# A change to a kernel

A Trainium2 kernel in raw Bass. Each change is traced through the code before it is run; then its result is given, and at the end why.

## The inputs

From the reference program:

~~~python
D_MODEL = 1024
BATCH = 1
SEQ = 256
DEPTH = 2
N_MIXERS = 2
N_CONV_LAYERS = (DEPTH + 1) // 2
N_ATTN_LAYERS = DEPTH // 2
N_HEADS = 16
HEAD_DIM = D_MODEL // N_HEADS
MOBA_BLOCK = 256
MOBA_TOP_K = 3
Q_CHUNK = 64
CONV_WIDTH = 31
D_FF = 4 * D_MODEL
N_MOD = 6
EPS = 1e-6
GRID_W = 64
CTX_LEN = 256
CHUNK = 128
A_WIDTH = 2 * D_MODEL
A_GROUPS = 8
A_GW = A_WIDTH // A_GROUPS
HEAD_DIM_2 = 64
N_HEADS_2 = D_MODEL // HEAD_DIM_2
N_KV_HEADS = N_HEADS_2 // 4
GQA_GROUP = N_HEADS_2 // N_KV_HEADS
B_WIDTH = N_HEADS_2 * HEAD_DIM_2
KV_WIDTH = N_KV_HEADS * HEAD_DIM_2
WINDOW = 128
ATT_BLOCK = 128
BAND = ATT_BLOCK + 2 * WINDOW
ROPE_AXIS_DIM = HEAD_DIM_2 // 2
ROPE_BASE = 10000.0
LN_EPS = 1e-5
NEG_INF = -1e30
_drawn_inputs = setup_inputs
def setup_inputs(seed=0):
    out = dict(first_inputs(seed))
    for name, value in second_inputs(seed + 1).items():
        if name != "x":
            out[name + "_2"] = value
    return out
def setup_inputs(seed=0):
    import zlib
    import numpy as np
    out = dict(_drawn_inputs(seed))
    spreads = {}
    factors = {'conv_b_in': 8.0,
     'conv_dw_b': 7.645,
     'conv_ln_b': 8.0,
     'conv_b_out': 8.0,
     'attn_q_norm_g': 8.0,
     'attn_k_norm_g': 6.382,
     'ctx_2': 8.0,
     'c_ctx_2': 4.108,
     'ada_b_2': 8.0,
     'ln_b_2': 4.027,
     'a_ln_g_2': 8.0,
     'a_ln_b_2': 8.0,
     'a_b_s_2': 8.0,
     'b_w_in_2': 2.703,
     'b_sink_2': 64.0,
     'b_w_out_2': 2.768}
    for name, (base, spread) in spreads.items():
        noise = np.random.default_rng([zlib.crc32(name.encode()), seed]).standard_normal(out[name].shape)
        drawn = base * np.exp(spread * noise) if base else spread * noise
        out[name] = __import__('jax').numpy.asarray(drawn.astype(out[name].dtype))
    for name, factor in factors.items():
        out[name] = (out[name] * factor).astype(out[name].dtype)
    return out
~~~

## The kernel

This version passes the check below. Parts that the changes do not touch are left out, as marked.

~~~python
import math
from contextlib import ExitStack
import numpy as np
import concourse.bass as bass
from concourse import mybir
P = 128
D = 1024
KT = D // P
T = 256
UC = 256
UNIT = KT * UC
RING = 4
SPLITS = 2
PAIRS = 3
# ... lines 15 to 36 left out
UNITS = []
for j in range(4):
    UNITS += [("conv_a", j), ("conv_g", j)]
CONV_OUT = len(UNITS)
# ... lines 41 to 57 left out
MIX_B = len(UNITS)
# ... lines 59 to 62 left out
NW = len(UNITS)
# ... lines 64 to 171 left out
RS_PAIR = {1: (CONV_OUT + 1) % PAIRS, 5: (MIX_B + 1) % PAIRS, 7: (NW + 1) % PAIRS}
# ... lines 173 to 185 left out
CONST = {}
# ... lines 187 to 199 left out
def build(nc, stream, first_in, cols_in, cond_in, const_in, x_in, ctx_in, ws_in, bs_in, out):
    with ExitStack() as ctx:
        def sb(name, shape, dt=F32):
            return ctx.enter_context(nc.sbuf_tensor(name, shape, dt))
        def sem(name):
            return ctx.enter_context(nc.semaphore(name))
# ... lines 206 to 213 left out
        HT = sb("HT", [P, KT * T])
# ... lines 215 to 236 left out
        token_rs = sb("token_rs", [P, 2])
        token_d = sb("token_d", [P, 2, 2])
        sm = sb("sm", [P, 3, 12])
        prod = ctx.enter_context(nc.psum_tensor("prod", [P, PAIRS, 1024], F32))
        misc = ctx.enter_context(nc.psum_tensor("misc", [P, 2, 512], F32))
# ... lines 242 to 247 left out
        first_mu, rest = rows[:, 0, :], rows[:, 1, :]
# ... lines 249 to 252 left out
        ones = con[:, CONST["ones"]:CONST["ones"] + P]
# ... lines 254 to 280 left out
        ROPED = [(Q[:, 2 * j:2 * j + 2, :], Q_hi[:, 2 * j:2 * j + 2, :], Q_lo[:, 2 * j:2 * j + 2, :])
# ... lines 282 to 285 left out
        H = HT[:, :].rearrange("p (k t) -> p k t", k=KT)
# ... lines 287 to 343 left out
        centred = sem("centred")
# ... lines 345 to 355 left out
        var_prep = sem("var_prep")
# ... lines 357 to 431 left out
        def pair(w):
            return prod[:, w % PAIRS, :]
        def conv_bank(j):
            if j == 3:
                return tiles(CONV_OUT - 1, T)
            bank = prod[:, 2, 0:2 * T] if j == 2 else misc[:, j, :]
# ... lines 438 to 447 left out
        def value_bank(c, t):
            if c % 2:
                return prod[:, 1, 512 * t:512 * (t + 1)] if t < 2 else misc[:, t - 2, :]
            return prod[:, 2 if t < 2 else 0, 512 * (t % 2):512 * (t % 2 + 1)]
# ... lines 452 to 454 left out
        def score_pair(p):
            return prod[:, 0 if p % 2 else 2, :]
# ... lines 457 to 460 left out
        def _(sp):
# ... lines 462 to 507 left out
            for k in range(0, KT, 2):
                sp.wait_ge(h_final, k + 2)
                sp.dma_start(out[:, k:k + 2, :], H[:, k:k + 2, :]).then_inc(out_stored, 16)
            sp.wait_ge(out_stored, 16 * (KT // 2))
        @block.scalar
        def _(act):
# ... lines 514 to 521 left out
            def squares(n, src, dst, ready, tiles_=range(KT)):
                for k in tiles_:
                    ready(k)
                    A(dst[:, k, :], src[:, k, :], ACT.Square).then_inc(sq_ready, 1)
            def rstd(n):
                _, var, rs, _ = stat_rows(n)
                if n in BY_TOKEN:
                    var = rs = token_rs[:, :]
                if n not in (2, 3, 4) and n not in FIRST_MEAN:
                    nc.scalar.preload_act_table(ACT.Sqrt)
                act.wait_ge(var_prep, VAR_DONE[n])
                A(rs, var, ACT.Sqrt).then_inc(rstd_ready, 1)
            def square_pairs(n, src, which):
                for k in which:
                    act.wait_ge(centred, 8 * LN_INDEX[n] + k + 2)
                    A(H[:, k:k + 2, :], src[:, k:k + 2, :], ACT.Square).then_inc(sq_ready, 2)
            def biased_hi(n, s, bias, src=H, c=0, first=None, which=range(KT)):
                first = 8 * n if first is None else first
                for k in which:
                    act.wait_ge(h_scaled, first + k + 1)
                    A(XH[:, k, c:c + T], src[:, k, :], ACT.Identity, bias=bias(k))\
                        .then_inc(acts_hi, 1)
            def modulated_hi(m, src, c, which):
                for k in which:
                    A(XH[:, k, c:c + T], src[:, k, :], ACT.Identity, bias=mod2[:, 0, m, k:k + 1],
# ... lines 547 to 584 left out
            def drain(w):
# ... lines 586 to 605 left out
                elif kind == "conv_out":
                    j = u[1]
                    act.wait_ge(mod_step, MOD_DONE[2])
                    if j < 2:
                        act.wait_ge(drained["dve"], DRAINED[CONV_OUT - 1][1])
# ... lines 611 to 631 left out
                elif kind in ("q", "k"):
                    j = u[1]
                    dst, sq = (Q, H) if kind == "q" else (K1, C)
# ... lines 635 to 681 left out
                if n in (2, 3, 4):
                    squares(n, X, H, lambda k: act.wait_ge(x_updated, LAST_XU[n] + k + 1),
# ... lines 684 to 693 left out
            def attention_1(a, b):
                for p in range(a, b):
                    if 5 <= p < KT + 5:
                        k = p - 5
                        act.wait_ge(alibi_out, k + 1)
                        A(XH[:, k, 0:T], misc[:, k % 2, 0:T], ACT.Copy).then_inc(acts_hi, 1)
# ... lines 700 to 709 left out
                    if 2 <= p < KT + 2:
                        h = p - 2
                        act.wait_ge(alibi_turned, 2 * h + 1)
                        A(PT1[0][:, h % 2, :], prod[:, 1, 0:3 * P], ACT.Copy).then_inc(alibi_copied_act, 1)
# ... lines 714 to 717 left out
            def roped_tiles_hi(a, b):
                for n in range(a, b):
                    src, hi, _ = ROPED[n]
                    act.wait_ge(roped, 3 * (n + 1))
                    A(hi, src, ACT.Copy).then_inc(roped_hi, 1)
            def copy_turned(h):
                for off in range(2):
                    act.wait_ge(pair_turned, 2 * h + off + 1)
                    A(PT2[:, off, h % 2, :], prod[:, 1, 512 * off:512 * (off + 1)], ACT.Copy)\
                        .then_inc(pair_copied, 1)
            def attention_2(a, b):
                for p in range(a, b):
                    if p == 2:
                        roped_tiles_hi(4, 5)
                    if p >= 6 and p % 2 == 0:
                        k = (p - 6) // 2
                        act.wait_ge(o_gated, k + 1)
                        A(XH[:, k, 0:T], H[:, k, :], ACT.Copy).then_inc(acts_hi, 1)
# ... lines 736 to 748 left out
            def boundary(n):
# ... lines 750 to 754 left out
                elif n == CONV_OUT:
                    nc.scalar.preload_act_table(ACT.Sqrt)
                    square_pairs(1, CV, (0, 2, 4))
                    squares(1, CV, H, lambda k: act.wait_ge(centred, k + 1), (6, 7))
                    rstd(1)
                    for k in range(KT + 1):
                        if k < KT:
                            act.wait_ge(h_scaled, 8 + k + 1)
                            A(TS[:, k, :], H[:, k, :], ACT.Silu, bias=cl("conv_ln_b", k))\
# ... lines 764 to 769 left out
                elif n == MIX_A:
                    act.wait_ge(row_sums, 1)
                    act.wait_ge(f_lo, 32)
                    A(RSB, misc[:, :, :].rearrange("p a (b c) -> p (a b) c", c=P), ACT.Copy)\
# ... lines 774 to 776 left out
                elif n == MIX_B:
                    squares(5, X, H, lambda k: act.wait_ge(x_updated, XU_A + 28 + k - 5), (6, 7))
                    rstd(5)
                    biased_hi(5, 8, lambda k: shift3[:, 0, k:k + 1], H, 0, 56)
# ... lines 781 to 791 left out
            squares(0, X, H, lambda k: None)
            rstd(0)
            nc.scalar.preload_act_table(ACT.Sigmoid)
            for q in range(4):
                act.wait_ge(h_scaled, 2 * q + 2)
                act.wait_ge(mod_step, 3 * (q + 1))
                for k in (2 * q, 2 * q + 1):
                    A(H[:, k, :], H[:, k, :], ACT.Identity, bias=mod1[:, 0, k:k + 1],
                      scale=mod1[:, 1, k:k + 1]).then_inc(h_ready, 1)
                act.wait_ge(h_ready, 2 * q + 2)
                A(XH[:, 2 * q:2 * q + 2, 0:T], H[:, 2 * q:2 * q + 2, :], ACT.Copy).then_inc(acts_hi, 2)
            split_hi(FIRST_UNITS)
            for s in range(FIRST_UNITS, NW + 2):
# ... lines 805 to 814 left out
                if s == CONV_OUT + 1:
                    shift_copies(3, (1, 2))
                    split_hi(CONV_OUT)
                    shift_copies(3, (3,))
                    conv_copy(1)
                if s == MIX_B:
                    act.wait_ge(groups_summed, 1)
                    A(groups_5, misc[:, 0, T:2 * T], ACT.Copy, scale=1.0 / CHANS).then_inc(groups_copied, 1)
                if FIRST_UNITS < s < NW and s not in AHEAD and s not in BEHIND and s != CONV_OUT:
                    split_hi(s)
                if s in (MIX_B + 2, MIX_B + 4):
                    c = T if s == MIX_B + 2 else 0
                    act.wait_ge(groups_summed, 2 if s == MIX_B + 2 else 3)
                    A(groups_6, misc[:, 1, c:c + T], ACT.Copy, scale=1.0 / CHANS).then_inc(groups_copied, 1)
# ... lines 829 to 878 left out
            squares(7, X, H, lambda k: act.wait_ge(x_updated, XU_B + k + 1), (6, 7))
            rstd(7)
            for k in range(KT):
                act.wait_ge(h_scaled, 72 + k + 1)
                A(H[:, k, :], H[:, k, :], ACT.Identity, bias=cl("ln_b_2", 8 + k)).then_inc(h_final, 1)
# ... lines 884 to 916 left out
        def _(dve):
            vec = nc.vector
            stt, ts, tt = vec.scalar_tensor_tensor, vec.tensor_scalar, vec.tensor_tensor
# ... lines 920 to 937 left out
            def dots(n, pieces=(0, 1)):
# ... lines 939 to 944 left out
                for i in pieces:
                    k = 2 * quarter + i
                    w = places[PLACE[n]][:, i * D:(i + 1) * D]
                    if block_no == 2:
                        vec.tensor_tensor_reduce(scrap, w, cond[:, 0, :], 1.0, 0.0, ALU.mult, ALU.add,
                                                 got[:, 0, k:k + 1]).then_inc(dot_done, 1)
                        dve.wait_ge(dot_done, count_dots())
                        ins = vec.tensor_tensor_reduce(w, w, cond[:, 1, :], 1.0, 0.0, ALU.mult, ALU.add,
                                                       got[:, 1, k:k + 1])
                    else:
                        ins = vec.tensor_tensor_reduce(w, w, cond[:, 0, :], 1.0, 0.0, ALU.mult, ALU.add,
# ... lines 956 to 966 left out
            def first_dots(part, q):
                i = FIRST_CHUNKS.index((part, q))
                for k in (2 * q, 2 * q + 1):
# ... lines 970 to 972 left out
                    ins = vec.tensor_tensor_reduce(w, w, cond[:, 0, :], 1.0, 0.0, ALU.mult, ALU.add,
# ... lines 974 to 978 left out
                if part == 1:
                    step(stt(out=m, in0=dot[:, 1, 0, 2 * q:2 * q + 2], scalar=1.0, in1=b, op0=ALU.add, op1=ALU.add))
                    dve.wait_ge(mod_step, count["mod"])
                    step(tt(m, m, cl("mix_g", 2 * q, 2), ALU.mult))
                else:
                    step(tt(m, dot[:, 0, 0, 2 * q:2 * q + 2], b, ALU.add))
            def add_first_squares():
                dve.wait_ge(sq_ready, KT)
                tt(H[:, 0:4, :], H[:, 0:4, :], H[:, 4:8, :], ALU.add).then_inc(first_added, 1)
                dve.wait_ge(first_added, 1)
                tt(H[:, 0:2, :], H[:, 0:2, :], H[:, 2:4, :], ALU.add).then_inc(first_added, 1)
            def scale_first():
                dve.wait_ge(rstd_spread, 1)
                for k in range(0, KT, 2):
                    tt(H[:, k:k + 2, :], X[:, k:k + 2, :], rs_row(0).unsqueeze(1).broadcast_to([P, 2, T]),
                       ALU.mult).then_inc(h_scaled, 2)
            def first_lo(q):
                dve.wait_ge(acts_hi, 2 * q + 2)
                tt(XL[:, 2 * q:2 * q + 2, 0:T], H[:, 2 * q:2 * q + 2, :],
                   XH[:, 2 * q:2 * q + 2, 0:T].bitcast(F32), ALU.subtract).then_inc(acts_lo, 2)
            def finish_vector(vi):
                block_no, layer, part = VECTORS[vi]
                dve.wait_ge(unit_consumed, consumed(LAST_CHUNK[vi]))
                if block_no == 1:
# ... lines 1003 to 1005 left out
                    if part in (1, 4):
                        step(stt(out=m, in0=got, scalar=1.0, in1=b, op0=ALU.add, op1=ALU.add))
                        dve.wait_ge(mod_step, count["mod"])
                        step(tt(m, m, cl("mix_g" if part == 1 else "mlp_g", 8 * layer, 8), ALU.mult))
                    else:
                        step(tt(m, got, b, ALU.add))
# ... lines 1012 to 1014 left out
                else:
                    for i in range(2):
                        got = dot[:, vi % 2, i, :]
                        b = cl("ada_b_2", 8 * (3 * layer + part), 8)
                        step(stt(out=mod2[:, 3 * layer + part, i, :], in0=got,
                                 scalar=1.0 if part == 1 else 0.0, in1=b, op0=ALU.add, op1=ALU.add))
                    if (layer, part) == (1, 1):
# ... lines 1022 to 1027 left out
                        for i in range(2):
                            step(tt(shift3[:, i, :], shift3[:, i, :], mod2[:, 3, i, :], ALU.add))
# ... lines 1030 to 1035 left out
            def centre(n, src):
# ... lines 1037 to 1039 left out
                ts(mu, bank[:, T:2 * T], 1.0 / D, None, ALU.mult).then_inc(mean_ready, 1)
                dve.wait_ge(mean_ready, m + 1)
                for k in range(KT):
                    tt(src[:, k, :], src[:, k, :], mu, ALU.subtract).then_inc(centred, 1)
            def take_first_mean(n, src, count):
                dve.wait_ge(first_summed, FIRST_INDEX[n] + 1)
                ts(first_mu, misc[:, 0, T:2 * T], 1.0 / (P * FIRST_MEAN[n]), None, ALU.mult).then_inc(mean_ready, 1)
                dve.wait_ge(mean_ready, LN_INDEX[n] + 1)
                for k in range(0, count, 2):
                    tt(src[:, k:k + 2, :], src[:, k:k + 2, :], first_mu.unsqueeze(1).broadcast_to([P, 2, T]),
                       ALU.subtract).then_inc(centred, 2)
            def add_squares(n, which):
                got = 3 * FIRST_INDEX[n]
                for i in which:
                    if i > 0:
                        dve.wait_ge(squares_added, got + i)
                    dve.wait_ge(sq_ready, 8 * n + (4, 6, 7)[i])
                    a, b = ((0, 2), (0, 2), (0, 1))[i]
                    c = (2, 4, 6)[i]
                    tt(H[:, a:b, :], H[:, a:b, :], H[:, c:c + b - a, :], ALU.add).then_inc(squares_added, 1)
            def take_rest_mean(n, src, eps):
                m = FIRST_INDEX[n]
                off = misc[:, 1, T:2 * T].unsqueeze(1).broadcast_to([P, 2, T])
                def recentre(k):
                    stt(out=src[:, k:k + 2, :], in0=off, scalar=-1.0 / D, in1=src[:, k:k + 2, :],
                        op0=ALU.mult, op1=ALU.add).then_inc(recentred, 1)
# ... lines 1066 to 1081 stand in the diff
                dve.wait_ge(rest_summed, m + 1)
                recentre(0)
                recentre(2)
                return recentre
            def add_rest(n, src):
                dve.wait_ge(x_updated, {5: XU_A + 30, 7: XU_B + 8}[n])
                tt(rest, src[:, 6, :], src[:, 7, :], ALU.add).then_inc(rest_added, 1)
            def variance(n, eps):
                _, var, _, bank = stat_rows(n)
                dve.wait_ge(stat_done, STAT_DONE[n])
                if n in BY_TOKEN:
                    var, bank = token_rs[:, :], misc[:, :, 0]
                else:
                    bank = bank[:, 0:T]
                ts(var, bank, 1.0 / D, eps, ALU.mult, ALU.add).then_inc(var_prep, 1)
                dve.wait_ge(var_prep, VAR_DONE[n] - 1)
                vec.reciprocal(var, var).then_inc(var_prep, 1)
# ... lines 1099 to 1108 left out
            def scale_tile(n, k, src, dst, gain):
                if n in FIRST_MEAN:
                    dve.wait_ge(recentred, 4 * FIRST_INDEX[n] + k // 2 + 1)
                stt(out=dst[:, k, :], in0=src[:, k, :], scalar=gain(k),
                    in1=rs_row(n) if n in BY_TOKEN else stat_rows(n)[2], op0=ALU.mult, op1=ALU.mult).then_inc(h_scaled, 1)
            def scale_and_split(n, s, src, dst, gain, bias, c=0, a=0, b=KT, recentre=None):
# ... lines 1115 to 1117 left out
                for k in range(a, b + 1):
                    if k < b:
                        scale_tile(n, k, src, dst, gain)
                    if recentre is not None and k in (1, 3):
                        recentre(k + 3)
                    if k >= a + 1:
                        dve.wait_ge(acts_hi, SET[s] + k)
                        stt(out=XL[:, k - 1, c:c + T], in0=dst[:, k - 1, :], scalar=bias(k - 1),
                            in1=XH[:, k - 1, c:c + T].bitcast(F32), op0=ALU.add, op1=ALU.subtract)\
                            .then_inc(acts_lo, 1)
            def modulate_and_split(s, m, src, c, first, a):
                for k in range(a, a + 3):
                    if k < a + 2:
                        ts(H[:, k, :], src[:, k, :], mod2[:, 1, m, k:k + 1],
                           mod2[:, 0, m, k:k + 1], ALU.mult, ALU.add).then_inc(h_scaled, 1)
                    if k >= a + 1:
                        dve.wait_ge(h_scaled, first + k)
                        dve.wait_ge(acts_hi, SET[s] + k)
                        tt(XL[:, k - 1, c:c + T], H[:, k - 1, :], XH[:, k - 1, c:c + T].bitcast(F32),
                           ALU.subtract).then_inc(acts_lo, 1)
            def join(w):
# ... lines 1139 to 1144 left out
                tt(dst, tiles(w, T), dst, ALU.add).then_inc(drained["sum"], 1)
            def drain(w, parts=(0, 1)):
# ... lines 1147 to 1152 left out
                if kind == "conv_g":
# ... lines 1154 to 1156 left out
                    for i in range(2):
                        k = 2 * j + i
                        ins = stt(out=U[:, k, PAD:PAD + T], in0=tiles(w - 1, T)[:, i, :],
                                  scalar=cl("conv_b_in", k), in1=g[:, i * T:(i + 1) * T],
                                  op0=ALU.add, op1=ALU.mult)
                    ins.then_inc(drained["dve"], 1)
                elif kind == "conv_out":
                    j = u[1]
                    for i in range(2):
                        k = 2 * j + i
                        dve.wait_ge(y_ready, k + 1)
                        update_x(lambda: tt(X[:, k, :], X[:, k, :], e[:, i * T:(i + 1) * T],
                                                  ALU.add))
# ... lines 1170 to 1175 left out
                elif kind in ("w2", "wo", "b_out"):
# ... lines 1177 to 1179 left out
                    for i in range(2):
# ... lines 1181 to 1199 left out
                        update_x(lambda: stt(out=X[:, k, :], in0=y[:, i, :],
                                                   scalar=g, in1=X[:, k, :], op0=ALU.mult,
                                                   op1=ALU.add))
# ... lines 1203 to 1222 left out
                elif kind == "a_out":
# ... lines 1224 to 1228 left out
                    for m, buf in enumerate((X, C)):
                        if m not in parts:
                            continue
                        for i in range(2):
# ... lines 1233 to 1240 left out
                            update_x(lambda: stt(
                                out=buf[:, k, :], in0=tiles(w, 2 * T)[:, i, m * T:(m + 1) * T],
                                scalar=mod2[:, 2, m, k:k + 1], in1=buf[:, k, :],
                                op0=ALU.mult, op1=ALU.add))
# ... lines 1245 to 1256 left out
            def rope(bank, dst, index):
# ... lines 1258 to 1262 left out
                tt(r, misc[:, bank, :].rearrange("p (i t) -> p i t", i=2), s2, ALU.mult)\
# ... lines 1264 to 1266 left out
                tt(dst, dst, r, ALU.add).then_inc(roped, 1)
                dve.wait_ge(roped, 3 * index + 3)
            def roped_tiles_lo(a, b):
                for n in range(a, b):
                    src, hi, lo = ROPED[n]
                    dve.wait_ge(roped_hi, n + 1)
                    tt(lo, src, hi.bitcast(F32), ALU.subtract).then_inc(roped_lo, 1)
            def qk_norm(w):
                if w == QKV + 4:
                    dve.wait_ge(q_sum, 1)
                    ts(rq, misc[:, 0, 0:T], 1.0 / DH, EPS, ALU.mult, ALU.add).then_inc(q_prep, 1)
                    dve.wait_ge(q_prep, 1)
                    vec.reciprocal(rq, rq).then_inc(q_prep, 1)
                if w == QKV + 5:
                    dve.wait_ge(q_rstd, 1)
                    ts(rq, rq, slopes, None, ALU.mult).then_inc(q_prep, 1)
                if w in (QKV + 6, QKV + 7):
                    for b in range(2):
# ... lines 1285 to 1287 left out
                        tt(dst, dst, misc[:, b, :].rearrange("p (i t) -> p i t", i=2), ALU.mult)\
                            .then_inc(q_final, 1)
                if w == QKV + 8:
                    dve.wait_ge(k_sum, 1)
                    ts(rk, misc[:, 0, 0:T], 1.0 / DH, EPS, ALU.mult, ALU.add).then_inc(k_prep, 1)
                    dve.wait_ge(k_prep, 1)
                    vec.reciprocal(rk, rk).then_inc(k_prep, 1)
                if w in (QKV + 9, QKV + 10):
                    for b in range(2):
# ... lines 1297 to 1299 left out
                        stt(out=dst, in0=dst, scalar=gqk[:, 0:1],
                            in1=misc[:, b, :].rearrange("p (i t) -> p i t", i=2), op0=ALU.mult,
                            op1=ALU.mult).then_inc(k_final, 1)
            def norm_values():
# ... lines 1304 to 1307 left out
                ts(vr[:, :], mv[:, :, 1], LN_EPS, None, ALU.add).then_inc(v_prep, 1)
# ... lines 1309 to 1311 left out
                for t in range(4):
                    ts(VA[:, t, :], VA[:, t, :], mv[:, t, 0:1], vr[:, t:t + 1], ALU.subtract,
                       ALU.mult).then_inc(v_normed, 1)
            def mix_values(j):
                n = 7 * j
                for i in range(2):
                    stt(out=RR[:, i, :], in0=RSB[:, j, :], scalar=cl("a_ln_b", 2 * j + i),
                        in1=BS[:, j, :], op0=ALU.mult, op1=ALU.add).then_inc(g_dve, 1)
                dve.wait_ge(g_dve, n + 2)
                dve.wait_ge(mixed, j + 1)
                for i in range(2):
                    stt(out=SM[:, i, :].rearrange("p (c q) -> p c q", c=4),
                        in0=misc[:, i, :].rearrange("p (c q) -> p c q", c=4),
                        scalar=cl("a_ln_g", 2 * j + i),
                        in1=RR[:, i, :].unsqueeze(1).broadcast_to([P, 4, P]),
                        op0=ALU.mult, op1=ALU.add).then_inc(g_dve, 1)
# ... lines 1328 to 1332 left out
            def mix_gates(j, w):
# ... lines 1334 to 1336 left out
                ts(TZ, TZ, 0.5, 0.5, ALU.mult, ALU.add).then_inc(g_dve, 1)
# ... lines 1338 to 1346 left out
            def attention_1(a, b):
                dve.wait_ge(params_loaded, 112)
                for p in range(a, b):
                    def maxima(off):
                        b = p % 3
                        slope = 2.0 ** (-8.0 * (2 * p + off + 1) / HEADS)
                        for t, (a, c) in enumerate(((0, P), (P, 3 * P))):
                            i = 2 * off + t
                            vec.tensor_tensor_reduce(
                                S1[off][:, b, a:c], score_pair(p)[:, 512 * off + a:512 * off + c],
                                alibi[:, a:c], -slope, 3.0e38, ALU.add, ALU.min,
# ... lines 1358 to 1363 left out
                    if p >= 5 and p < KT + 5:
                        k = p - 5
                        dve.wait_ge(acts_hi, SET[4] + k + 1)
                        tt(XL[:, k, 0:T], misc[:, k % 2, 0:T], XH[:, k, 0:T].bitcast(F32),
# ... lines 1368 to 1370 left out
                    if 1 <= p <= KT:
# ... lines 1372 to 1375 left out
                        for t, (a, c) in enumerate(((0, P), (P, 3 * P))):
                            m = S1[0][:, e, a:c]
                            ts(m, m, sm[:, e, 8 + t:9 + t], None, ALU.mult).then_inc(alibi_scaled_dve, 1)
                    if 2 <= p < KT + 2:
                        h = p - 2
                        dve.wait_ge(alibi_turned, 2 * h + 2)
                        vec.tensor_copy(PT1[1][:, h % 2, :], prod[:, 1, 512:512 + 3 * P])\
                            .then_inc(alibi_copied_dve, 1)
            def scale_even(p):
# ... lines 1385 to 1389 left out
                ts(m, m, sm[:, e, 4:5], None, ALU.mult).then_inc(scaled_dve, 1)
            def attention_2(a, b):
                dve.wait_ge(sink_negated, 1)
                for p in range(a, b):
                    if p == 2:
                        scale_even(2)
                    if p < HEADS:
# ... lines 1397 to 1400 left out
                        for off in range(2):
                            h = head_of(k, off)
                            vec.tensor_tensor_reduce(
                                S2[off][:, b, 0:512], score_pair(p)[:, 512 * off:512 * (off + 1)],
                                window[:, t, :], -SCALE, neg_sink[:, h:h + 1], ALU.add, ALU.min,
# ... lines 1406 to 1410 left out
                    if p >= 5 and p % 2 == 1:
                        k = (p - 5) // 2
                        dve.wait_ge(pair_out, 2 * (k + 1))
                        tt(H[:, k, :], misc[:, k % 2, 0:T], SZ[:, k, :], ALU.mult).then_inc(o_gated, 1)
                    if p >= 6 and p % 2 == 0:
                        k = (p - 6) // 2
                        dve.wait_ge(acts_hi, SET[10] + k + 1)
                        tt(XL[:, k, 0:T], H[:, k, :], XH[:, k, 0:T].bitcast(F32), ALU.subtract)\
                            .then_inc(acts_lo, 1)
            def boundary(n):
                if n in (MLP0, QKV, MLP1):
# ... lines 1422 to 1424 left out
                    scale_and_split(i, s, X, H, lambda k: mod1[:, scale, k:k + 1],
                                    lambda k: mod1[:, shift, k:k + 1])
                elif n == CONV_OUT:
                    def take_conv(k):
                        stt(out=CV[:, k, :], in0=conv_bank(k // 2)[:, k % 2, :], scalar=cl("conv_dw_b", k),
                            in1=first_mu, op0=ALU.add, op1=ALU.subtract).then_inc(centred, 1)
# ... lines 1431 to 1436 left out
                    tt(rest, CV[:, 4, :], CV[:, 5, :], ALU.add).then_inc(rest_added, 1)
# ... lines 1438 to 1441 left out
                    tt(rest, rest, CV[:, 6, :], ALU.add).then_inc(rest_added, 1)
# ... lines 1443 to 1446 left out
                    tt(rest, rest, CV[:, 7, :], ALU.add).then_inc(rest_added, 1)
                    recentre = take_rest_mean(1, CV, EPS)
                    dve.wait_ge(rstd_spread, BY_TOKEN.index(1) + 1)
                    for k in range(KT + 2):
                        if k < KT:
                            scale_tile(1, k, CV, H, lambda k: cl("conv_ln_g", k))
# ... lines 1453 to 1461 left out
                elif n == MIX_B:
                    add_rest(5, X)
                    recentre = take_rest_mean(5, X, LN_EPS)
                    scale_and_split(5, 8, X, H, lambda k: gain3[:, 0, k:k + 1],
# ... lines 1466 to 1491 left out
            for s in range(FIRST_UNITS, NW + 2):
# ... lines 1493 to 1501 left out
                if s == CONV_OUT + 1:
# ... lines 1503 to 1505 left out
                    split_lo(CONV_OUT)
                if s < NW:
                    while at < WHERE[s] - (s == CONV_OUT):
# ... lines 1509 to 1512 left out
                    if s > FIRST_UNITS and s not in AHEAD and s not in BEHIND and s != CONV_OUT:
                        split_lo(s)
                    if s != CONV_OUT:
# ... lines 1516 to 1546 left out
                if s in (MIX_B + 6, MIX_B + 7):
                    dve.wait_ge(rs_copied, 1)
                    for k in range(4 * (s - (MIX_B + 6)), 4 * (s - (MIX_B + 5))):
                        stt(out=X[:, k, :], in0=X[:, k, :], scalar=cl("ln_g_2", k),
# ... lines 1551 to 1565 left out
                    modulate_and_split(7, 0, X, 0, 48, 2 * j)
            add_rest(7, X)
            recentre = take_rest_mean(7, X, LN_EPS)
            dve.wait_ge(rstd_spread, len(BY_TOKEN))
            for k in range(KT):
                scale_tile(7, k, X, H, lambda k: cl("ln_g_2", 8 + k))
                if k in (1, 3):
                    recentre(k + 3)
        @block.tensor
        def _(pe):
            mm = nc.tensor.matmul
            def sum_tiles(bank, c, src, ready, which=range(KT), count=KT, done=stat_done):
                for k in which:
                    ready(k)
                    ins = mm(misc[:, bank, c:c + T], ones, src[:, k, :], start=(k == 0),
                             stop=(k == count - 1), skip_group_check=True)
                if k == count - 1:
# ... lines 1583 to 1602 stand in the diff
                sum_tiles(1 if n == 6 else 0, 0, src,
                          lambda k: pe.wait_ge(sq_ready, 8 * n + k + 1), which)
            def early_sums(n, j):
                which = (2 * j, 2 * j + 1)
                if n == 5:
                    sum_tiles(0, T, X, lambda k: pe.wait_ge(x_updated, XU_A + 16 + 4 * j + 2), which,
                              FIRST_MEAN[5], first_summed)
                elif n == 7:
                    pe.wait_ge(o_gated, KT)
                    sum_tiles(0, T, X, lambda k: pe.wait_ge(x_updated, XU_B + k + 1), which,
                              FIRST_MEAN[7], first_summed)
                else:
# ... lines 1615 to 1621 stand in the diff
            def keep_busy(w, count):
                for _ in range(count):
                    mm(tiles(w, T)[:, 0, :], ones, con[:, 0:T], start=True, stop=True)
            def spread_rstd(n):
                pe.wait_ge(rstd_ready, n + 1)
                for b in range(2):
                    ins = mm(rs_row(n)[:, P * b:P * (b + 1)], token_rs[:, b:b + 1].broadcast_to([P, P]),
                             ident, start=True, stop=True)
                ins.then_inc(rstd_spread, 1)
            def group_sums(bank, c, src, ready, which, last):
                for k in which:
                    ready(k)
                    g = k % 4
                    ins = mm(misc[CHANS * g:CHANS * (g + 1), bank, c:c + T], ones[:, 0:CHANS], src[:, k, :],
                             start=(k < 4), stop=(k + 4 >= last), skip_group_check=True)
                if k == last - 1:
                    ins.then_inc(groups_summed, 1)
            def group_total(n, bank, c, src, done):
                pe.wait_ge(groups_copied, n)
                mm(misc[:, bank, c:c + T], ones, src, start=True, stop=True).then_inc(done, 1)
            def conv(j):
# ... lines 1643 to 1645 left out
                for i in range(2):
                    for q in range(STEPS):
                        for g in range(SHIFTS):
                            ins = mm(conv_bank(j)[CHANS * g:CHANS * (g + 1), i, :],
# ... lines 1650 to 1658 left out
            def three(out, lhs_hi, lhs_lo, rhs_hi, rhs_lo, start, stop):
                mm(out, lhs_hi, rhs_hi, start=start, stop=False)
                mm(out, lhs_hi, rhs_lo, start=False, stop=False)
                return mm(out, lhs_lo, rhs_hi, start=False, stop=stop)
            def joined(out, lhs_hi, lhs_lo, rhs, start, stop):
                mm(out.rearrange("p (h t) -> p h t", h=2), lhs_hi, rhs, start=start, stop=stop)
                return mm(out[:, 0:T], lhs_lo, rhs[:, 0, :], start=False, stop=stop, skip_group_check=True)
            def first_part(w, q):
# ... lines 1667 to 1669 left out
                for k in (2 * q, 2 * q + 1):
                    for i in range(2):
                        c = UC * k + P * i
                        ins = mm(tiles(w, T)[:, i, :], raw[:, w, c:c + P], H[:, k, :], start=(k == 0), stop=(k == KT - 1))
# ... lines 1674 to 1684 left out
            def unit(w):
# ... lines 1686 to 1701 left out
                keep_busy(w, KEEP_BUSY.get(w, 0))
                if w in SPREAD_IN:
                    n, count = SPREAD_IN[w]
                    spread_rstd(n)
                    keep_busy(w, count)
# ... lines 1707 to 1774 left out
            def head_sums(src, done):
                for parity in range(2):
                    for g in range(4):
                        ins = mm(misc[CHANS * g:CHANS * (g + 1), 0, 0:T], by_head[:, CHANS * parity:CHANS * (parity + 1)],
                                 src[:, 2 * g + parity, :], start=(parity == 0), stop=(parity == 1),
                                 skip_group_check=True)
                ins.then_inc(done, 1)
            def head_spread(half, r, final, done):
                if half:
                    pe.wait_ge(final, 2)
                for parity in range(2):
                    for b in range(2):
                        g = 2 * half + b
                        ins = mm(misc[:, b, T * parity:T * (parity + 1)],
# ... lines 1789 to 1791 left out
            def after(w):
                kind = UNITS[w][0]
                if w == QKV + 4:
# ... lines 1795 to 1797 left out
                    head_sums(H, q_sum)
# ... lines 1799 to 1808 left out
                if (kind == "a_u" and UNITS[w][1]) or UNITS[w] == ("a_z", 0):
# ... lines 1810 to 1813 left out
                    for i in range(2):
                        for t in range(4):
                            c = UC * j + P * i
                            ins = mm(misc[:, i, P * t:P * (t + 1)], VA[:, t, c:c + P], WS[:, j, :],
                                     start=True, stop=True)
                    ins.then_inc(mixed, 1)
                if kind == "b_z":
# ... lines 1821 to 1824 left out
                    mm(misc[:, ROPE_BANK[j], :], perm, Q[:, 2 * j:2 * j + 2, :], start=True, stop=True)\
                        .then_inc(turned, 1)
                    if j == 2:
                        pe.wait_ge(drained["act"], ACT_DONE[UNITS.index(("b_k", 0))])
                        pe.wait_ge(roped, 3 + 1)
                        mm(misc[:, 1, :], perm, K2[:, :, 0:T], start=True, stop=True)\
                            .then_inc(turned, 1)
            def attention_1(start, end):
                for p in range(start, end):
                    if p < KT:
# ... lines 1835 to 1840 left out
                        for t, (a, c) in enumerate(((0, P), (P, 3 * P))):
                            for off in range(2):
                                r = 64 * off
                                ins = mm(score_pair(p)[:, 512 * off + a:512 * off + c],
# ... lines 1845 to 1847 left out
                    if 2 <= p < KT + 2:
# ... lines 1849 to 1851 left out
                        for off in range(2):
# ... lines 1853 to 1855 left out
                            for c in range(3):
                                o = 512 * off + P * c
                                ins = nc.tensor.transpose(prod[:, 1, o:o + P],
                                                          S1[off][:, h % 3, P * c:P * (c + 1)], ident)
                            ins.then_inc(alibi_turned, 1)
                    if 3 <= p < KT + 3:
# ... lines 1862 to 1866 left out
                        for c, (t, a) in enumerate(((0, 0), (1, 0), (1, P))):
                            for off in range(2):
                                r = 64 * off
                                v = V1[:, a // P, DH * (2 * h + off):DH * (2 * h + off + 1)]
                                ins = mm(misc[r:r + DH, h % 2, P * t:P * (t + 1)], v,
# ... lines 1872 to 1874 left out
            def attention_2(start, end):
                for p in range(start, end):
                    if p < HEADS:
# ... lines 1878 to 1884 left out
                        for term in range(3):
                            for off in range(2):
# ... lines 1887 to 1889 left out
                                ins = mm(score_pair(p)[:, 512 * off:512 * (off + 1)], q, key,
                                         start=(term == 0), stop=(term == 2))
                        ins.then_inc(pair_scored, 1)
                    if 2 <= p < HEADS + 2:
# ... lines 1894 to 1896 left out
                        for off in range(2):
# ... lines 1898 to 1900 left out
                            for c in range(4):
                                o = 512 * off + P * c
                                ins = nc.tensor.transpose(prod[:, 1, o:o + P],
                                                          S2[off][:, h % 3, P * c:P * (c + 1)], ident)
                            ins.then_inc(pair_turned, 1)
                    if p >= 3:
                        h = p - 3
                        k, t = h // 2, h % 2
                        pe.wait_ge(pair_copied, 2 * (h + 1))
                        if k >= 2:
                            pe.wait_ge(o_gated, k - 1)
                        for c in range(4):
                            for off in range(2):
                                g = 2 * (k // 4) + off
                                ins = mm(misc[64 * off:64 * off + DH, k % 2, P * t:P * (t + 1)],
                                         V2[:, c, DH * g:DH * (g + 1)],
                                         PT2[:, off, h % 2, P * c:P * (c + 1)],
                                         start=(c == 0), stop=(c == 3))
                        ins.then_inc(pair_out, 1)
            def boundary(n):
                if n in (MLP0, QKV, MLP1):
                    for j in (2, 3):
                        early_sums({MLP0: 2, QKV: 3, MLP1: 4}[n], j)
                elif n == CONV_OUT:
                    conv(1)
                    conv_sums(0)
# ... lines 1927 to 1932 stand in the diff
                elif n == MIX_A:
                    pe.wait_ge(params_loaded, 112)
                    pe.wait_ge(late_loaded, 32)
                    for g in range(2):
                        ins = mm(misc[:, g, :], ones, WS[:, 4 * g:4 * (g + 1), :], start=True, stop=True)
                    ins.then_inc(row_sums, 1)
                elif n == MIX_B:
                    token_columns(5)
                elif n == B_OUT:
                    attention_2(2, HEADS + 3)
            pe.wait_ge(params_loaded, 32)
            pe.wait_ge(cond_sigmoid, 1)
            for b in range(2):
                ins = mm(prod[:, 2, 512 * b:512 * (b + 1)], ones[0:1, :], cond_row[:, 512 * b:512 * (b + 1)],
                         start=True, stop=True)
            ins.then_inc(cond_spread, 1)
            keep_busy(1, 9)
            pe.wait_ge(first_added, 2)
            for b in range(2):
                for k in range(2):
                    ins = mm(misc[:, b, 0:1], H[:, k, P * b:P * (b + 1)], ones[:, 0:1], start=(k == 0), stop=(k == 1))
            ins.then_inc(stat_done, 1)
            keep_busy(1, 2)
            spread_rstd(0)
            keep_busy(1, 5)
            pe.wait_ge(cond_ready, 1)
            first_part(0, 0)
            keep_busy(1, 3)
            first_part(1, 0)
            keep_busy(2, 4)
# ... lines 1963 to 1984 left out
def _unit(w, r0, c0):
    return w[r0:r0 + D, c0:c0 + UC].reshape(KT, P, UC).transpose(1, 0, 2).reshape(P, UNIT)
def _half(w, r0, c0):
    return w[r0:r0 + D // 2, c0:c0 + 2 * UC].reshape(KT // 2, P, 2 * UC).transpose(1, 0, 2).reshape(P, UNIT)
def _units(f):
# ... lines 1990 to 1993 left out
    bq = b_in[:, 0:D][:, rows]
    bz = b_in[:, D + 2 * UC:2 * D + 2 * UC][:, rows]
    bo = b_out[rows, :]
    A = 2 * D
    for u in UNITS:
        kind, j = u[0], u[-1]
        yield {
            "conv_a": lambda: _unit(conv_in, 0, UC * j),
            "conv_g": lambda: _unit(conv_in, 0, D + UC * j),
            "conv_out": lambda: _unit(conv_out, 0, UC * j),
            "w1": lambda: _unit(f["mlp_w1"][u[1]], 0, D * u[2] + UC * j),
            "w2": lambda: _unit(f["mlp_w2"][u[1]], D * u[2], UC * j),
            "q": lambda: _unit(qkv, 0, UC * j),
            "k": lambda: _unit(qkv, 0, D + UC * j),
            "v": lambda: _unit(qkv, 0, 2 * D + UC * j),
            "wo": lambda: _unit(wo, 0, UC * j),
            "a_u": lambda: _unit(a_in, 0, UC * j),
            "a_v": lambda: _half(a_in, D // 2 * (j % 2), A + 2 * UC * (j // 2)),
            "a_z": lambda: _unit(a_in, 0, 2 * A + UC * j),
            "a_out": lambda: _unit(a_out, D * u[1], UC * j),
            "b_q": lambda: _unit(bq, 0, UC * j),
            "b_k": lambda: _unit(b_in, 0, D),
            "b_v": lambda: _unit(b_in, 0, D + UC),
# ... lines 2017 to 2019 left out
def _stream(f):
    weights = list(_units(f))
    out = np.empty((NS, P, UNIT), np.float32)
    for n, s in enumerate(STREAM):
        if s[0] == "w":
            out[n] = weights[s[1]]
        else:
            block, layer, part = VECTORS[s[1]]
            w = f["ada_w" if block == 1 else "ada_w_2"][layer]
            c0 = D * part + 2 * P * s[2]
            out[n] = w[:, c0:c0 + 2 * P].T.reshape(2, P, D).transpose(1, 0, 2).reshape(P, UNIT)
    return out
def _first(f):
    out = np.empty((2 * len(FIRST_CHUNKS), P, D), np.float32)
    for i, (part, q) in enumerate(FIRST_CHUNKS):
        c0 = D * part + 2 * P * q
        out[2 * i:2 * i + 2] = f["ada_w"][0][:, c0:c0 + 2 * P].T.reshape(2, P, D)
# ... lines 2037 to 2039 left out
def _params(f):
# ... lines 2041 to 2051 left out
    taps = np.zeros((STEPS * SHIFTS, D), np.float32)
# ... lines 2053 to 2060 left out
def _constants():
# ... lines 2062 to 2066 left out
    put("ones", np.ones((P, P)))
# ... lines 2068 to 2098 left out
def kernel(**inputs):
# ... lines 2100 to 2102 left out
    arrays = {
# ... lines 2104 to 2106 left out
        "cond_rows": np.ascontiguousarray(np.broadcast_to(
            np.stack([f["c"][0], f["c_2"][0], f["c_ctx_2"]])[None], (P, 3, D))),
# ... lines 2109 to 2120 left out
    return np.ascontiguousarray(got.transpose(1, 0, 2).reshape(D, T).T)[None]
~~~

## The check

Each version is built for the chip and then run in the instruction-level simulator with its race detector on. The run must end, and the outputs must be finite and agree with the reference within bounds. A version can fail by a data race, a semaphore race, a deadlock, NaN or inf, wrong values, a read of memory that it has not written, or a refusal by the build. The simulator fills memory that was never written with NaN and refuses most reads of bytes that still belong to an earlier tile.

## Change 1, to the kernel above

~~~diff
--- before.py
+++ after.py
@@ -1066,16 +1066,16 @@
                 done = VAR_DONE[n] - 6
                 mean, less = token_d[:, 0, :], token_d[:, 1, :]
                 dve.wait_ge(squares_turned, m + 1)
-                ts(token_rs[:, :], misc[:, 0, 0:2], 1.0 / D, eps, ALU.mult, ALU.add).then_inc(var_prep, 1)
+                ts(token_rs[:, :], misc[:, 0, 0:T:P], 1.0 / D, eps, ALU.mult, ALU.add).then_inc(var_prep, 1)
                 dve.wait_ge(rest_turned, m + 1)
-                ts(mean, prod[:, RS_PAIR[n], 0:2], 1.0 / D, None, ALU.mult).then_inc(var_prep, 1)
+                ts(mean, prod[:, RS_PAIR[n], 0:T:P], 1.0 / D, None, ALU.mult).then_inc(var_prep, 1)
                 dve.wait_ge(var_prep, done + 2)
                 stt(out=less, in0=mean, scalar=-1.0, in1=mean, op0=ALU.mult, op1=ALU.mult).then_inc(var_prep, 1)
                 dve.wait_ge(var_prep, done + 3)
                 tt(less, less, token_rs[:, :], ALU.add).then_inc(var_prep, 1)
                 dve.wait_ge(var_prep, done + 4)
                 dve.wait_ge(stat_done, STAT_DONE[n])
-                stt(out=token_rs[:, :], in0=prod[:, RS_PAIR[n], 512:514], scalar=1.0 / D, in1=less,
+                stt(out=token_rs[:, :], in0=prod[:, RS_PAIR[n], 512:512 + T:P], scalar=1.0 / D, in1=less,
                     op0=ALU.mult, op1=ALU.add).then_inc(var_prep, 1)
                 dve.wait_ge(var_prep, done + 5)
                 vec.reciprocal(token_rs[:, :], token_rs[:, :]).then_inc(var_prep, 1)
@@ -1583,20 +1583,20 @@
                     ins.then_inc(done, 1)
             def token_columns(n):
                 def column(out, src, b, start, stop):
-                    return mm(out[:, b:b + 1], src[:, P * b:P * (b + 1)], ones[:, 0:1], start=start, stop=stop)
+                    return mm(out[:, P * b:P * (b + 1)], src[:, P * b:P * (b + 1)], ones, start=start, stop=stop)
                 m = FIRST_INDEX[n]
                 pe.wait_ge(squares_added, 3 * (m + 1))
                 for b in range(2):
                     for k in range(2):
-                        ins = column(misc[:, 0, 0:2], H[:, k, :], b, k == 0, k == 1)
+                        ins = column(misc[:, 0, 0:T], H[:, k, :], b, k == 0, k == 1)
                 ins.then_inc(squares_turned, 1)
                 pe.wait_ge(rest_added, REST_DONE[n])
                 for b in range(2):
-                    ins = column(prod[:, RS_PAIR[n], 0:2], rest, b, True, True)
+                    ins = column(prod[:, RS_PAIR[n], 0:T], rest, b, True, True)
                 ins.then_inc(rest_turned, 1)
                 pe.wait_ge(sq_ready, 8 * (n + 1))
                 for b in range(2):
-                    ins = column(prod[:, RS_PAIR[n], 512:514], H[:, KT - 1, :], b, True, True)
+                    ins = column(prod[:, RS_PAIR[n], 512:512 + T], H[:, KT - 1, :], b, True, True)
                 ins.then_inc(stat_done, 1)
                 mm(misc[:, 1, T:2 * T], ones, rest, start=True, stop=True).then_inc(rest_summed, 1)
             def sum_squares(n, src, which=range(KT)):
@@ -1615,7 +1615,7 @@
                     for k in which:
                         pe.wait_ge(sq_ready, 8 * n + k + 1)
                         for b in range(2):
-                            ins = mm(misc[:, b, 0:1], H[:, k, P * b:P * (b + 1)], ones[:, 0:1],
+                            ins = mm(misc[:, b, 0:P], H[:, k, P * b:P * (b + 1)], ones,
                                      start=(k == 0), stop=(k == KT - 1), skip_group_check=True)
                     if k == KT - 1:
                         ins.then_inc(stat_done, 1)
@@ -1927,6 +1927,7 @@
                     conv(2)
                     conv_sums(1)
                     conv(3)
+                    keep_busy(CONV_OUT, 4)
                     token_columns(1)
                 elif n == WO:
                     attention_1(2, KT + 4)
~~~

### Trace

1. The diff, hunk by hunk.
   - DVE, `take_rest_mean`: three PSUM reads go from two adjacent columns (`0:2`, `0:2`, `512:514`) to columns 0 and 128 of a 256-column span (`0:T:P`, `0:T:P`, `512:512 + T:P`). They touch `misc` bank 0 and both banks of `prod` pair `RS_PAIR[n]`.
   - PE, `token_columns`: `column` now writes 128 columns per b with all of `ones` as the moving operand. The spans become `misc[:, 0, 0:T]`, `prod[:, RS_PAIR[n], 0:T]` and `512:512 + T`.
   - PE, `early_sums`, else branch: `misc[:, b, 0:1]` becomes `misc[:, b, 0:P]`, moving operand `ones`.
   - PE, `boundary(CONV_OUT)`: `keep_busy(CONV_OUT, 4)` is added between `conv(3)` and `token_columns(1)`. It writes `tiles(CONV_OUT, T)[:, 0, :]` and has no wait or increment.

2. Do the strided reads meet the right sums? A slice `0:256:128` has elements 0 and 128, so its shape is [P, 2], equal to `token_rs` and `mean`. `512:768:128` gives 512 and 640. For b = 0, `column` writes 0:128; for b = 1, 128:256. The result is `src[:, 128b:128b+128].T @ ones`, whose every column holds the partition sum for the token of that output partition. Column 0 therefore holds tokens 0 to 127 and column 128 tokens 128 to 255, exactly what the old columns 0 and 1 held. The step between the two elements is along the free dimension, and each `stt` here takes at most one PSUM tensor input. Closed.

3. Are the wider matmuls legal? Stationary is [128, 128], moving is `ones` [128, 128], output is [128, 128] fp32, 512 bytes, within one bank. The 512:768 span sits in the pair's second bank. For b = 0 the k = 0, 1 group closes before b = 1 starts, so the clear by b = 1's `start` costs no open sum. Closed by `k == 0, k == 1` inside the outer b loop.

4. Does the growth reach a neighbour's live columns? In `misc` bank 0 the first mean is at `T:2 * T`; the new span ends at 256. `misc[:, 1, T:2 * T]` holds the rest sum, in another bank. In the `RS_PAIR` pair, the spans 0:256 and 512:768 begin in the same banks as before. A `start` already covered those banks' written bits, but data in 2:256 was formerly left alone. For n = 1, `RS_PAIR[1] = (8 + 1) % 3 = 0`; the convolution banks are `misc` 0 and 1, pair 2 and pair 1. Pair 0 last held unit 6, `conv_a` 3, which the DVE drain of unit 7 reads. `token_columns(1)` waits for squares of centred tiles, which DVE produces after that drain. Closed for n = 1. For n = 5 and 7 the last users' lines are partly left out; the printed waits on `squares_added` and `rest_added` come before the writes and are unchanged.

5. `early_sums` for n = 2, 3, 4: does 0:P break `variance`? It reads `misc[:, :, 0]`, column 0 of both banks, and that column has the same sum. Both b groups lie in different banks, so interleaving k over b clears nothing of the other. Closed by `bank = ... misc[:, :, 0]`.

6. The added `keep_busy`. `UNITS` gets four rounds of two entries, so `CONV_OUT = 8`. `pair(w)` is `prod[:, w % PAIRS, :]`, and 8 % 3 = 2. The helper `tiles` is itself left out, but `conv_bank(3)` returns `tiles(CONV_OUT - 1, T)`, and several drains use `tiles(w, ...)` for unit w's product, so it views `pair(w)`. Tile 0 is therefore at the start of pair 2: `prod[:, 2, 0:256]`, in its first bank.

7. Who holds pair 2 then? `bank = prod[:, 2, 0:2 * T] if j == 2 else misc[:, j, :]`: the result of `conv(2)` is in pair 2, columns 0 to 511. Its reader is `take_conv(k)`, with `in0=conv_bank(k // 2)[:, k % 2, :]`. For k = 4 this is `conv_bank(2)[:, 0, :]`, for k = 5 `[:, 1, :]`. So the four matmuls of `keep_busy(CONV_OUT, 4)` overwrite exactly the bytes `take_conv(4)` reads, with `start=True`, and use the bank `take_conv(5)` reads.

8. Can the PE reach them only after `take_conv(4)`? PE order is `conv(1)`, `conv_sums(0)`, `conv(2)`, `conv_sums(1)`, `conv(3)`, `keep_busy`, `token_columns(1)`. `keep_busy` is a bare loop of `mm`. The first wait that proves DVE took tile 4 is `pe.wait_ge(squares_added, 3 * (m + 1))` inside `token_columns`: it needs `sq_ready` from squares of `centred` tiles, the last addition waiting for `8 * n + 7`. That wait stands after the new matmuls and cannot protect them.

9. Does a wait in `conv(3)` or `conv_sums(1)` order it instead? Some of those lines are left out. What is printed: `take_conv` subtracts `first_mu`, so it needs the first mean from the sums, and it runs after those sums. ACT does `shift_copies(3, (3,))` before `conv_copy(1)`, so ACT's share of the inputs for `conv(3)` is prepared before that copy of the second convolution result. `conv(3)` writes pair 1, whose former content (unit 7) DVE consumed in `drain`, earlier than the boundary. Neither its data nor its bank requires tile 4 to have been taken. No printed line supplies the edge.

10. Could duration save it? `conv(3)` has 2 × STEPS × SHIFTS matmuls, so DVE may well finish `take_conv(4)` first. That is timing and not a semaphore edge. The Trainium skill's PSUM page says an engine read and a TensorE write on one bank and quadrant must be guarded by semaphore, by bank; a collision is a hardware error. The race detector asks for the ordering, so the pair DVE read and PE write is flagged even when the values survive.

11. Is the write before `keep_busy` ordered? `conv(2)` and `keep_busy` both run on PE, whose matmuls complete in program order, so this pair is ordered. The later unit 8 product in pair 2 follows `token_columns(1)` and its wait, which explains why the earlier code was protected there. The uncovered pair is only `keep_busy` against `take_conv(4)` and `take_conv(5)`.

12. Weighing. The stride and widening hunks keep the arithmetic. The filler matmuls go into pair 2 while it still holds convolution tiles 4 and 5, and the protecting wait comes one call too late. If DVE were late the values would also be wrong, but the unordered access is met first. No wait is added and no increment is removed, so no deadlock arises from the diff. The remaining doubt is a hidden wait in `conv(3)`. The forecast is a data race on `prod` pair 2.

Verdict before the run: it fails with a data race (chance of passing: 12 in 100).

### Result

The version failed with a data race.

~~~text
PsumBankConflict: PSUM bank conflict (core 0): PE WRITE(prod) and the earlier DVE READ(prod) both use PSUM bank 4, partitions 0-31, and nothing orders them: the earlier instruction is DVE instruction #125 and engine PE is only synchronized with DVE instructions through #114.
Prior Instruction I-2479 : DVE TensorScalarPtr wait:S[centred]>=5 out=[dt.float32@V_set+3584:[[8192, 128], [1, 256]]] in=[dt.float32@prod_set+2304:[[3072, 128], [1, 256]], dt.float32@col_set+197:[[562, 128], [1, 1]], dt.float32@rows_set:[[768, 128], [1, 256]]] op0=AluOpType.add reverse0=False op1=AluOpType.subtract reverse1=False apply_transpose=False is_tensor_scalar_addr=False is_scalar_tensor_tensor=True is_tensor_tensor_scan=False negate_second_output=False  update:S[centred]++1
Current Instruction I-5274 :  PE Matmult out=[dt.float32@prod_set+2048:[[3072, 128], [1, 256]]] in=[dt.float32@con_set:[[545, 128], [1, 256]], dt.float32@con_set+128:[[545, 128], [1, 128]]] start_tensor_calc=True stop_tensor_calc=True tile_size=(128, 128) tile_position=(0, 0) 
~~~

## Trying a fix

Steps 6 to 8 found it. PE's `prod_set+2048` is the filler's tile in pair 2; DVE #125 at `+2304` is `take_conv(5)`, same bank 4, beyond #114. The filler needs a free bank without waiting for those reads: pair 0, `RS_PAIR[1]`.

~~~diff
--- before.py
+++ after.py
@@ -1928,5 +1928,5 @@
                     conv_sums(1)
                     conv(3)
-                    keep_busy(CONV_OUT, 4)
+                    keep_busy(CONV_OUT + 1, 4)
                     token_columns(1)
                 elif n == WO:
~~~

9 % 3 = 0, so the four matmuls write pair 0, which no convolution result uses. Its last printed reader is the DVE drain of unit 7, which also makes the `U` tiles that `conv(3)` needs, so that read is likely ordered already. `token_columns(1)` overwrites the span later on PE. No count changes. The risk is a left-out reader of pair 0, or a conflict in the widened columns that this fault hid. Chance of passing: 87 in 100.

The patched version passed the check.

The run confirms that pair 0 is ordered for the filler as the simulator sees it; the patched version was not run on a chip. The patch cures the fault and gives up nothing of the change. That the drain of unit 7 is ordered through `conv(3)` was inferred past left-out lines; the pass fits it but does not show which wait does it. The widened columns passed with the rest, not alone.

## Why change 1 failed

The rule is the message's and that of the Trainium skill's PSUM page: two engines on one bank and quadrant must be ordered, whatever the columns. Before the change, the wait for `squares_added` inside `token_columns(1)` stood before unit 8 next wrote pair 2; the filler came ahead of it.

On a chip, overlap in time would raise `PSUM_COLLISION` and could corrupt the read; a late `take_conv(4)` would read filler. Neither was run on a chip.

The trace in hindsight. Steps 7 and 8 decided it. The message settles the doubt of steps 9 and 12 about a hidden wait in `conv(3)`: whatever waits stand there, they take PE no further than #114. It also bears out step 6's placement of the unseen `tiles`. The reported pair is the `take_conv(5)` that step 7 named as sharing the bank; the read of `take_conv(4)` is not the one reported.

Step 4's closure for n = 5 and 7 rested on left-out lines, as did step 9's reading of `conv_copy(1)`; the patched version kept the widened columns and passed in the simulator. Step 9 also said that DVE consumed unit 7's product, in pair 1, in `drain`. For unit 7 the printed DVE drain reads `tiles(w - 1, T)`, which is unit 6 in pair 0, and `g`, whose definition is left out, so the printed drain does not show that.

To carry over. When filler matmuls are added, compute which PSUM pair their unit index selects and check that a PE wait before them, not one inside the next call, covers every earlier access to that bank by another engine, including accesses to other columns.
